# A change to a kernel

A Trainium2 kernel in Tile. Each change is traced through the code before it is run; then its result is given, and at the end why.

## The inputs

From the reference program:

~~~python
D_MODEL = 1024
BATCH = 1
SEQ = 1024
DEPTH = 1
D_MIX = D_MODEL
ATTN_HEADS = 8
ATTN_KV_HEADS = 2
ATTN_HEAD_DIM = 64
ATTN_GROUP = ATTN_HEADS // ATTN_KV_HEADS
WINDOW = 128
BLOCK = 128
N_BUCKETS = 32
MAX_DISTANCE = 128
GDN_HEADS = 4
GDN_HEAD_DIM = 128
CONV_K = 5
CHUNK = 64
N_DIR = 2
D_FF = 4 * D_MODEL
EPS = 1e-6
ATTN_Q = ATTN_HEADS * ATTN_HEAD_DIM
ATTN_KV = ATTN_KV_HEADS * ATTN_HEAD_DIM
GDN_W = GDN_HEADS * GDN_HEAD_DIM
D_IN = ATTN_Q + 2 * ATTN_KV + 4 * GDN_W + 2 * N_DIR * GDN_HEADS
SPLIT_POINTS = (ATTN_Q,
                ATTN_Q + ATTN_KV,
                ATTN_Q + 2 * ATTN_KV,
                ATTN_Q + 2 * ATTN_KV + 3 * GDN_W,
                ATTN_Q + 2 * ATTN_KV + 4 * GDN_W,
                ATTN_Q + 2 * ATTN_KV + 4 * GDN_W + N_DIR * GDN_HEADS)
N_BRANCH = 3
BRANCH_WIDTH = D_MODEL // 2
POOL_WINDOWS = (2, 4, 8, 16)
N_POOL_GROUPS = len(POOL_WINDOWS)
POOL_GROUP = BRANCH_WIDTH // N_POOL_GROUPS
CONV_K_2 = 3
SB_HEAD_DIM = 64
def setup_inputs(seed=0):
    out = dict(first_inputs(seed))
    for name, value in second_inputs(seed + 1).items():
        if name != "x":
            out[name + "_2"] = value
    return out
def setup_inputs(seed=0):
    import zlib
    import numpy as np
    out = dict(_drawn_inputs(seed))
    spreads = {}
    factors = {'norm_mix_w': 2.724,
     'attn_sink': 64.0,
     'gdn_norm_w': 4.465,
     'conv_b_2': 8.0,
     'norm_ffn_w': 8.0}
    for name, (base, spread) in spreads.items():
        noise = np.random.default_rng([zlib.crc32(name.encode()), seed]).standard_normal(out[name].shape)
        drawn = base * np.exp(spread * noise) if base else spread * noise
        out[name] = __import__('jax').numpy.asarray(drawn.astype(out[name].dtype))
    for name, factor in factors.items():
        out[name] = (out[name] * factor).astype(out[name].dtype)
    return out
~~~

## The kernel

This version passes the check below. Parts that the changes do not touch are left out, as marked.

~~~python
from contextlib import ExitStack
import numpy as np
import concourse.bass as bass
import concourse.tile as tile
from concourse import mybir
from concourse._compat import with_exitstack
F32 = mybir.dt.float32
F32R = mybir.dt.float32r
AF = mybir.ActivationFunctionType
ALU = mybir.AluOpType
AX = mybir.AxisListType
PSUM = bass.MemoryType.PSUM
DRAM = bass.MemoryType.DRAM
P = 128
T = 1024
NEG = -1e30
EPS = 1e-6
_BACK = [0, 1, 2, 3, 4, 5, 6, 7, 8, 8, 8, 8] + [9] * 4 + [10] * 7 + [11] * 9 + [12] * 14 + [13] * 18 + [14] * 27 + [15] * 38
def _bucket(rel):
    return _BACK[abs(rel)] + (16 if rel > 0 else 0)
def _constants():
    i = np.arange(P)
# ... lines 23 to 35 left out
    for u in range(512):
        r = u - 255
        if abs(r) <= 128:
            rel[_bucket(r), u] = 1.0
        else:
            rel[32:, u] = NEG
    return {"cst": np.ascontiguousarray(cst), "rel": rel}
@with_exitstack
def tile_hybrid_layers(ctx, tc, a, out):
    nc = tc.nc
    act, dve, gp, pe, sp = nc.scalar, nc.vector, nc.gpsimd, nc.tensor, nc.sync
    dma = sp.dma_start
    put = act.dma_start
    def pool(c, name, bufs=1, **k):
        k.setdefault("reuse_waits", "tile")
        return c.enter_context(tc.tile_pool(name=name, bufs=bufs, **k))
    act.preload_act_table_set("natural_log_exp_and_others")
    cp = pool(ctx, "const")
    sm = pool(ctx, "small", 4)
    wp = pool(ctx, "weights")
    tp = pool(ctx, "tmp", 4)
    pmc = ctx.enter_context(ExitStack())
    pm = [pool(pmc, "pmm", 2, space=PSUM)]
    dr = pool(ctx, "dram", 1, space=DRAM)
    def scratch(name, shape):
        return dr.tile(shape, F32, name=name, tag=name)
    def tmp(tag="t", bufs=3):
        return tp.tile([P, 512], F32, name=tag, tag=tag, bufs=bufs)
    def f32(x):
        return x.bitcast(F32)
    ident = cp.tile([P, P], F32, name="ident")
    dma(ident, a["cst"][:, 0:P])
    cc = cp.tile([P, 4], F32, name="cc")
    dve.memset(cc[:, 0:1], 1.0)
    dve.memset(cc[:, 1:2], 1.28e-10)
    dve.memset(cc[:, 2:3], -0.5)
    dve.memset(cc[:, 3:4], 0.5)
    one, c_gdn, mhalf, phalf = (cc[:, j : j + 1] for j in range(4))
    junk = cp.tile([P, 512], F32, name="junk")
    def split(H, L, src, eng=None):
        act.copy(H, src)
        (eng or dve).tensor_sub(L, src, f32(H))
    busy = [False]
    def weight(src, n=1):
        raw = wp.tile([P, 512], F32, name="raw", tag="raw", bufs=3)
        dma(raw.rearrange("p (k m) -> p k m", k=n), src.rearrange("(k p) m -> p k m", p=P))
        H, L = (wp.tile([P, 512], F32R, name=f"w{q}", tag=f"w{q}", bufs=8) for q in "hl")
        if busy[0]:
            dve.tensor_copy(H, raw)
            gp.tensor_sub(L, raw, f32(H))
        else:
            split(H, L, raw, gp)
        return H, L
    def rows(W, k, c0):
        return weight(W[k * P : (k + 1) * P, c0 : c0 + 512])
    def cols(W, c0, n, K=8):
        g = [weight(W[k * P : (k + n) * P, c0 : c0 + 512 // n], n) for k in range(0, K, n)]
        def tile_of(k, m):
            c = (k % n) * (512 // n) + m * P
            return tuple(x[:, c : c + P] for x in g[k // n])
        return tile_of
    def dense(*args, **kw):
        for _ in dense_parts(*args, **kw):
            pass
    def dense_parts(W, c0, n, acts, epi, K=8, by_half=False):
        g = cols(W, c0, n, K)
        M = 4 // n
        for m, h in [(m, h) for h in range(2) for m in range(M)] if by_half else [(m, h) for m in range(M) for h in range(2)]:
            ps = acc512()
            for k in range(K):
                mm3(ps, g(k, m), acts[k][h], k == 0, k == K - 1)
                if k < K - 1:
                    yield
            epi(m, h, ps)
            yield
    def mm3(ps, A, B, first, last, asl=slice(None), bsl=slice(None)):
        pe.matmul(ps, A[0][:, asl], B[0][:, bsl], start=first, stop=False)
        pe.matmul(ps, A[0][:, asl], B[1][:, bsl], start=False, stop=False)
        pe.matmul(ps, A[1][:, asl], B[0][:, bsl], start=False, stop=last)
    def acc512():
        return pm[0].tile([P, 512], F32, name="mm", tag="mm")
    def sigmoid(s, x):
        act.activation(s, x, AF.Exp, scale=-1.0)
        dve.tensor_scalar(s, s, 1e18, 1.0, op0=ALU.min, op1=ALU.add)
        act.activation(s, s, AF.Ln)
        act.activation(s, s, AF.Exp, scale=-1.0)
    def rstd_of(halves):
        st = sm.tile([P, 8], F32, name="st", tag="st")
        for j in range(2):
            act.activation(junk, halves[j], AF.Square, accum_out=st[:, j : j + 1])
        return rstd_from(st)
    def rstd_from(sums):
        st = sm.tile([P, 8], F32, name="st2", tag="st2")
        dve.tensor_add(st[:, 2:3], sums[:, 0:1], sums[:, 1:2])
        dve.tensor_scalar(st[:, 3:4], st[:, 2:3], 1.0 / T, EPS, op0=ALU.mult, op1=ALU.add)
        gp.tensor_tensor(st[:, 4:5], st[:, 3:4], mhalf, op=ALU.pow)
        return st[:, 4:5]
    def to_units(halves, rs, i, wb, U, banks):
        cs = slice((i % 4) * P, (i % 4) * P + P)
        for j in range(2):
            xs = tmp()
            dve.scalar_tensor_tensor(xs, halves[j], rs, wb[:, 512 * j : 512 * j + 512], op0=ALU.mult, op1=ALU.mult)
            ps = banks[j]
            for q in range(4):
                pe.transpose(ps[:, q * P : q * P + P], xs[:, q * P : q * P + P], ident)
            H, L = (u[:, :, cs] for u in U[i // 4][j])
            pq = ps.rearrange("p (k t) -> p k t", k=4)
            act.copy(H, pq)
            dve.tensor_sub(L, pq, f32(H))
    def units(pl, name):
        return [[(pl.tile([P, 4, 512], F32R, name=f"{name}h", tag=name), pl.tile([P, 4, 512], F32R, name=f"{name}l", tag=name))
                 for _ in range(2)] for _ in range(2)]
    def kts(U, n=8):
        return [[tuple(u[:, k % 4, :] for u in U[h][k // 4]) for h in range(2)] for k in range(n)]
    W1 = a["w_in"][0]
    qa_d, ka_d = scratch("qa_d", [512, T]), scratch("ka_d", [P, T])
    gk_d, gq_d, gv_d = (scratch(f"g{n}_d", [4, P, T]) for n in "kqv")
    zs_d = scratch("zs_d", [512, T])
    at_d = scratch("at_d", [8, P, 4, P])
    line_d, wide_d = scratch("line_d", [8, 512]), scratch("wide_d", [8, P, 512])
    gc_d, eg_d = scratch("gc_d", [64, P]), scratch("eg_d", [64, P])
    kv_d = scratch("kv_d", [8, 2, P, 512])
    e_d = scratch("e_d", [8, 2, P, 512])
    xbq_d = [[scratch(f"{n}{d}_d", [8, 4, P, P]) for d in range(2)] for n in ("inv", "key", "qry")]
    rb = ctx.enter_context(ExitStack())
    mk = pool(rb, "masks")
    gates = pool(rb, "gates")
    masks = mk.tile([P, 5, P], F32, name="masks")
    tri = (masks[:, 0, :], masks[:, 1, :])
    ones = masks[:, 2, :]
    neg = (masks[:, 3, :], masks[:, 4, :])
    G = {n: gates.tile([P, 2, 8, 4], F32, name=f"G{n}", tag=f"G{n}") for n in
         ("gc", "gl", "beta", "eg", "ed", "el", "br")}
    NR = gates.tile([P, 8, 4], F32, name="NR")
    R2 = gates.tile([P, 8, 4], F32, name="R2")
    SS = gates.tile([P, 8, 4], F32, name="SS")
    bc = gates.tile([P, 24], F32, name="bc")
    cw = gates.tile([P, 5, 12], F32, name="cw")
    gnw = gates.tile([P, 1], F32, name="gnw")
    pb = ctx.enter_context(ExitStack())
    pg = pool(pb, "pg", 2, space=PSUM)
    def bank():
        return pg.tile([P, 512], F32, name="g", tag="g")
    def bank2():
        return pg.tile([P, 512], F32, name="g2", tag="g2", bufs=2)
    halves = pg.tile([P, 2, 4, 64], F32, name="gi", tag="gi", bufs=1)
    by_tap = halves.rearrange("p d h c -> p (d h c)")
    def bank3():
        return pg.tile([P, 512], F32, name="g3", tag="g3", bufs=1)
    vap = pool(rb, "va")
    VA = vap.tile([P, 8, 2, 2, 64], F32R, name="VA")
    AB = vap.tile([P, 8, 16], F32, name="AB")
    sx = ctx.enter_context(ExitStack())
    xp = pool(sx, "xn", 8, side="right")
    s1 = ctx.enter_context(ExitStack())
    cvp = pool(s1, "cv", 4)
    ip = pool(s1, "inv", 1)
    up = pool(s1, "up", 2)
    def up_tile(tag, n=1, bufs=None):
        bufs = bufs or 2
        t = up.tile([P, n, 512], F32, name=tag, tag=tag, bufs=bufs)
        return t[:, 0, :] if n == 1 else t
    XU = units(xp, "xn")
    XN = kts(XU)
    wb = ip.tile([P, T], F32, name="wb", tag="U", bufs=2)
    for i in range(8):
        hx = cvp.tile([P, T + 4], F32, name="cv", tag="cv")[:, :T].rearrange("p (j c) -> p j c", j=2) if 0 < i < 5 else up_tile("e", 2)
        hv = [hx[:, j, :] for j in range(2)]
        dma(hx, a["x"][0][i * P : (i + 1) * P, :].rearrange("p (j c) -> p j c", j=2))
        if i == 0:
            dma(wb, a["norm_mix_w"][0].partition_broadcast(P))
        to_units(hv, rstd_of(hv), i, wb, XU, [bank(), bank2()])
    cur = {}
    def conv_epi(seg, dst):
        def epi(m, h, ps):
            if h == 0:
                cv = cvp.tile([P, T + 4], F32, name="cv", tag="cv")
                cur[seg, m] = cv
                gp.memset(cv[:, 0:2], 0.0)
                gp.memset(cv[:, T + 2 : T + 4], 0.0)
            cv = cur[seg, m]
            act.copy(cv[:, 2 + 512 * h : 514 + 512 * h], ps)
            if h == 0:
                return
            for hh in range(2):
                acc, s = (up_tile("tc", bufs=4) for _ in range(2))
                o = 512 * hh
                c = 4 * seg + m
                part = by_tap if seg != 1 or hh else bank3()
                if seg == 1:
                    act.activation(part, cv[:, o : o + 512], AF.Copy, scale=cw[:, 0, c : c + 1])
                else:
                    dve.tensor_scalar(part, cv[:, o : o + 512], cw[:, 0, c : c + 1], None, op0=ALU.mult)
                for t in range(1, 5):
                    dve.scalar_tensor_tensor(acc if t == 4 else part, cv[:, o + t : o + t + 512], cw[:, t, c : c + 1], part,
                                             op0=ALU.mult, op1=ALU.add)
                sigmoid(s, acc)
                gp.tensor_mul(acc, acc, s)
                put(dst[m, :, o : o + 512], acc)
        return epi
    def q_epi(m, h, ps):
        t = tmp()
        act.activation(t, ps, AF.Copy, scale=0.125)
        put(qa_d[m * P : (m + 1) * P, h * 512 : (h + 1) * 512], t)
    def k_epi(m, h, ps):
        t = up_tile("tq")
        act.copy(t, ps)
        put(ka_d[:, h * 512 : (h + 1) * 512], t)
    def kv_epi(m, h, ps):
        if m == 0:
            return k_epi(m, h, ps)
        t = up_tile("tq")
        act.copy(t, ps)
        pt = bank()
        for q in range(4):
            pe.transpose(pt[:, q * P : q * P + P], t[:, q * P : q * P + P], ident)
        v = pt.rearrange("p (i k d) -> p i k d", i=4, k=2)
        H, L = (VA[:, 4 * h : 4 * h + 4, :, s, :] for s in range(2))
        for i in range(4):
            act.copy(H[:, i], v[:, i])
            dve.tensor_sub(L[:, i], v[:, i], f32(H[:, i]))
    def ab_epi(m, h, ps):
        t = up_tile("tq")
        act.copy(t[:32], ps[:32])
        pt = bank()
        for q in range(4):
            pe.transpose(pt[:, q * 32 : q * 32 + 32], t[:32, q * P : q * P + P], ident[:32, :32])
        ab = pt[:, :P].rearrange("p (i s c) -> p i s c", i=4, s=2)
        act.copy(AB[:, 4 * h : 4 * h + 4, :], ab[:, :, 0])
        dve.tensor_add(AB[:, 4 * h : 4 * h + 4, :], AB[:, 4 * h : 4 * h + 4, :], ab[:, :, 1])
    raw = wp.tile([P, 512], F32, name="raw", tag="raw", bufs=3)
    dma(raw[:, 0:P].rearrange("p (k m) -> p k m", k=8), W1[:, 2816:2832].rearrange("(k p) m -> p k m", p=P))
    WAB = wp.tile([P, 512], F32R, name="wh", tag="wh", bufs=8)[:, 0 : 2 * P].rearrange("p (k s m) -> p k s m", k=8, s=2)
    split(WAB[:, :, 0], WAB[:, :, 1], raw[:, 0:P].rearrange("p (k m) -> p k m", k=8), gp)
    cr = tmp()
    dma(cr[:60, 0:P], a["conv_w"][0].rearrange("t (j p) -> (t j) p", p=P))
    ps = bank()
    pe.transpose(ps[:, 0:60], cr[:60, 0:P], ident[:60, :60])
    dve.tensor_copy(cw, ps[:, 0:60].rearrange("p (t j) -> p t j", t=5))
    dma(masks, a["cst"][:, P : 6 * P].rearrange("p (m c) -> p m c", c=P))
    dma(bc[:, 0:8], a["gdn_dt_bias"][0].rearrange("d h -> (d h)").partition_broadcast(P))
    dma(bc[:, 8:16], a["gdn_a_log"][0].rearrange("d h -> (d h)").partition_broadcast(P))
    dma(bc[:, 16:24], a["attn_sink"][0].partition_broadcast(P))
    dma(gnw, a["gdn_norm_w"].rearrange("o p -> p o"))
    for h in range(2):
        ps = acc512()
        for k in range(8):
            for n in range(2):
                pe.matmul(ps[:32], WAB[:, k].rearrange("p s m -> p (s m)"), XN[k][h][n], start=k + n == 0, stop=k + n == 8)
        ab_epi(0, h, ps)
    def project(c0, epi):
        for j in range(2):
            dense(W1, c0 + 256 * j, 2, XN, lambda m, h, ps, j=j: epi(2 * j + m, h, ps))
    A8 = AB[:, :, 0:8].rearrange("p c (d h) -> p d c h", d=2)
    B8 = AB[:, :, 8:16].rearrange("p c (d h) -> p d c h", d=2)
    def b24(c):
        return bc[:, c : c + 8].rearrange("p (d o h) -> p d o h", d=2, o=1).to_broadcast([P, 2, 8, 4])
    w1, w2 = G["ed"], G["el"]
    for d in range(2):
        dve.tensor_tensor(w1[:, d], A8[:, d], b24(0)[:, d], op=ALU.add)
    act.activation(w2, w1, AF.Abs)
    act.activation(w2, w2, AF.Exp, scale=-1.0)
    act.activation(w2, w2, AF.Ln, bias=one)
    dve.scalar_tensor_tensor(w1, w1, 0.0, w2, op0=ALU.max, op1=ALU.add)
    act.activation(bc[:, 8:16], bc[:, 8:16], AF.Exp)
    for d in range(2):
        dve.scalar_tensor_tensor(w1[:, d], w1[:, d], -1.0, b24(8)[:, d], op0=ALU.mult, op1=ALU.mult)
        dve.tensor_copy(w2[:, d], B8[:, d])
    sigmoid(G["beta"], w2)
    ps = bank()
    for d in range(2):
        pe.matmul(ps[:, 32 * d : 32 * d + 32], tri[d], w1[:, d].rearrange("p c h -> p (c h)"), start=True, stop=True)
    pe.matmul(ps[:, 64:128], ones, w1.rearrange("p d c h -> p (d c h)"), start=True, stop=True)
    flat = {n: G[n].rearrange("p d c h -> p (d c h)") for n in G}
    dve.tensor_copy(flat["gc"], ps[:, 0:64])
    dve.tensor_copy(flat["gl"], ps[:, 64:128])
    act.activation(flat["eg"], flat["gc"], AF.Exp)
    dve.tensor_sub(flat["ed"], flat["gl"], flat["gc"])
    act.activation(flat["ed"], flat["ed"], AF.Exp)
    act.activation(flat["el"], flat["gl"], AF.Exp)
    ps = bank()
    pe.transpose(ps[:64, :P], flat["gc"], ident)
    t = up_tile("kt")
    dve.tensor_copy(t[:64, :P], ps[:64, :P])
    put(gc_d, t[:64, :P])
    act.activation(t[:64, P : 2 * P], t[:64, :P], AF.Exp)
    put(eg_d, t[:64, P : 2 * P])
    dve.tensor_scalar(flat["eg"], flat["eg"], -1.0, None, op0=ALU.mult)
    def chunk_of(src, c, tag):
        t = up_tile(tag)
        dma(t.rearrange("p (h c) -> p h c", h=4), src[:, :, c * P : (c + 1) * P].rearrange("h p c -> p h c"))
        return t
    def hs(h):
        return slice(h * P, (h + 1) * P)
    def by_head(x):
        return x.rearrange("p (h c) -> p h c", h=4)
    project(1280, conv_epi(1, gk_d))
    for c in range(8):
        e = up_tile("e", 2)
        g4 = gc_d.rearrange("(d c h) t -> c d (h t)", d=2, c=8)[c]
        dma(e, g4.partition_broadcast(P))
        for d in range(2):
            for h in range(4):
                dve.scalar_tensor_tensor(e[:, d, hs(h)], e[:, d, hs(h)], G["gc"][:, d, c, h : h + 1], neg[d],
                                         op0=ALU.subtract, op1=ALU.min)
            act.activation(e[:, d], e[:, d], AF.Exp)
        put(e_d[c].rearrange("d i j -> i d j"), e)
    z4 = ip.tile([P, P], F32, name="z4")
    dve.tensor_scalar(z4, G["beta"][:, 0, 0, 0:1].to_broadcast([P, P]), 0.0, None, op0=ALU.mult)
    for d in range(2):
        dma(xbq_d[0][d].rearrange("c h i j -> i (c h) j"), z4.unsqueeze(1).to_broadcast([P, 32, P]))
    for c in range(8):
        kT = chunk_of(gk_d, c, "kT")
        ps = bank()
        for h in range(4):
            pe.transpose(ps[:, hs(h)], kT[:, hs(h)], ident)
        kt = up_tile("kt")
        act.copy(kt, ps)
        put(kv_d[c, 0], kt)
        for h in range(4):
            act.activation(junk[:, 0:P], kt[:, hs(h)], AF.Square, accum_out=SS[:, c, h : h + 1])
        dve.tensor_scalar(SS[:, c], SS[:, c], EPS, None, op0=ALU.add)
        dve.reciprocal(R2[:, c], SS[:, c])
        gp.tensor_tensor(NR[:, c], SS[:, c], phalf.to_broadcast([P, 4]), op=ALU.pow)
        for d in range(2):
            dve.tensor_mul(G["br"][:, d, c], G["beta"][:, d, c], R2[:, c])
        kk = bank2()
        for h in range(4):
            pe.matmul(kk[:, hs(h)], kT[:, hs(h)], kT[:, hs(h)], start=True, stop=True)
        e = up_tile("e", 2)
        dma(e, e_d[c].rearrange("d i j -> i d j"))
        b = up_tile("b", 2)
        for d in range(2):
            for h in range(4):
                dve.scalar_tensor_tensor(b[:, d, hs(h)], kk[:, hs(h)], G["br"][:, d, c, h : h + 1], e[:, d, hs(h)],
                                         op0=ALU.mult, op1=ALU.mult)
            put(xbq_d[1][d][c].rearrange("h i j -> i h j"), by_head(b[:, d]))
    for d in range(2):
        U = ip.tile([P, 32, 32], F32, name="U", tag="U", bufs=2)
        X = ip.tile([P, 32, 32], F32, name="X", tag="X", bufs=2)
        M = ip.tile([P, 31, 31], F32, name="M", tag="M", bufs=2)
        for b in range(4):
            r = slice(32 * b, 32 * b + 32)
            dma(U[r], xbq_d[1][d].rearrange("c h i j -> (c h) i j")[:, r, r])
        dve.tensor_scalar(U, U, -1.0, None, op0=ALU.mult)
        gp.memset(X, 0.0)
        gp.memset(X.rearrange("p i j -> p (i j)")[:, 0:1024:33], 1.0)
        for s in range(1, 32):
            i = 31 - s if d == 0 else s
            r = slice(i + 1, 32) if d == 0 else slice(0, i)
            m = M.rearrange("p a b -> p (a b)")[:, : s * s].rearrange("p (a b) -> p a b", a=s)
            dve.tensor_tensor(m, U[:, i, r].unsqueeze(1).to_broadcast([P, s, s]),
                                             X[:, r, r].rearrange("p j c -> p c j"), op=ALU.mult)
            dve.tensor_reduce(X[:, i, r], m, axis=AX.X, op=ALU.add)
        for b in range(4):
            r = slice(32 * b, 32 * b + 32)
            dma(xbq_d[0][d].rearrange("c h i j -> (c h) i j")[:, r, r], X[r])
    dense(W1, 512, 2, XN, kv_epi, by_half=True)
    rbt = tmp()
    dma(rbt[:32, 0:8], a["rel_bias"])
    oh = tmp()
    dma(oh[:32], a["rel"][0:32])
    ps = bank()
    pe.matmul(ps[:8, :], rbt[:32, 0:8], oh[:32], start=True, stop=True)
    ml = tmp()
    dma(ml[:8], a["rel"][32:40])
    dve.tensor_add(ml[:8], ps[:8, :], ml[:8])
    put(line_d, ml[:8])
    dma(wide_d, line_d.unsqueeze(1).to_broadcast([8, P, 512]))
    def z_epi(m, h, ps):
        t = tmp()
        act.copy(t, ps)
        put(zs_d[m * P : (m + 1) * P, h * 512 : (h + 1) * 512], t)
    PV, PQ, PZ, PA = (1792, conv_epi(2, gv_d)), (768, conv_epi(0, gq_d)), (2304, z_epi), (0, q_epi)
    project(*PV)
    for c in (0, 7, 1, 6, 2, 5, 3, 4):
        vT = chunk_of(gv_d, c, "kT")
        ps = bank3()
        for h in range(4):
            pe.transpose(ps[:, hs(h)], vT[:, hs(h)], ident)
        t = up_tile("kt")
        for h in range(4):
            act.activation(t[:, hs(h)], ps[:, hs(h)], AF.Copy, scale=NR[:, c, h : h + 1])
        put(kv_d[c, 1], t)
    project(*PQ)
    for c in (0, 7, 1, 6, 2, 5, 3, 4):
        kT, qT = chunk_of(gk_d, c, "kT"), chunk_of(gq_d, c, "qT")
        ps = bank2()
        for h in range(4):
            pe.matmul(ps[:, hs(h)], kT[:, hs(h)], qT[:, hs(h)], start=True, stop=True)
        e = up_tile("e", 2)
        dma(e, e_d[c].rearrange("d i j -> i d j"))
        for d in range(2):
            for h in range(4):
                dve.scalar_tensor_tensor(e[:, d, hs(h)], ps[:, hs(h)], G["br"][:, d, c, h : h + 1], e[:, d, hs(h)],
                                         op0=ALU.mult, op1=ALU.mult)
            put(xbq_d[2][d][c].rearrange("h i j -> i h j"), by_head(e[:, d]))
    s1.close()
    s2 = ctx.enter_context(ExitStack())
    xb = pool(s2, "xb", 3)
    ut = pool(s2, "ut", 6)
    ld = pool(s2, "ld", 3)
    stp = pool(s2, "state", 4)
    op = pool(s2, "o", 8)
    def ldt(tag="l1", bufs=None):
        return ld.tile([P, 512], F32, name=tag, tag=tag, bufs=bufs)
    def utt():
        return ut.tile([P, 512], F32, name="ut", tag="ut")
    def scaled(eng, o, x, g):
        eng.tensor_tensor(o.rearrange("p (h c) -> p h c", h=4), x.rearrange("p (h c) -> p h c", h=4),
                          g.unsqueeze(2).to_broadcast([P, 4, P]), op=ALU.mult)
    state = [None, None]
    OC = {}
    def chunk(step, d):
        return step if d == 0 else 7 - step
    inv = {}
    def invert(step, d):
        c = chunk(step, d)
        Xt, Bt = (xb.tile([P, 512], F32, name=n, tag=n, bufs=b) for n, b in (("X", XB), ("B", 3)))
        for n, t in enumerate((Xt, Bt)):
            dma(by_head(t), xbq_d[n][d][c].rearrange("h i j -> i h j"))
        X, B = by_head(Xt), by_head(Bt)
        Tt = by_head(utt())
        dve.transpose(Tt, X)
        a, b = d, 1 - d
        def blocks(x, n, q):
            return x.rearrange("p h (r q c) -> p h r q c", q=2, c=n)[:, :, :, q]
        ps = halves[:, d]
        for h in range(4):
            pe.matmul(ps[:, h], B[:, h], blocks(Tt, 32, a)[:, h], start=True, stop=True)
        Qs = by_head(utt())
        gp.memset(blocks(Qs, 32, b), 0.0)
        act.copy(blocks(Qs, 32, a), ps.rearrange("p h (r c) -> p h r c", r=2))
        yield
        p2 = halves[:, d]
        for h in range(4):
            pe.matmul(p2[:, h], Qs[:, h], blocks(X, 32, b)[:, h], start=True, stop=True)
        for n in range(2):
            r = slice(64 * n + 32 * a, 64 * n + 32 * a + 32)
            cs = slice(64 * n + 32 * b, 64 * n + 32 * b + 32)
            dve.tensor_sub(X[r, :, cs], X[r, :, cs], p2[r, :, 32 * n : 32 * n + 32])
            if n == d:
                dve.transpose(Tt[cs, :, r], X[r, :, cs])
        yield
        ra, rb = slice(64 * a, 64 * a + 64), slice(64 * b, 64 * b + 64)
        ps = halves[:, d]
        for h in range(4):
            pe.matmul(ps[:, h], B[:, h], Tt[:, h, ra], start=True, stop=True)
        Qs = by_head(utt())
        gp.memset(Qs[:, :, rb], 0.0)
        act.copy(Qs[:, :, ra], ps)
        yield
        p2 = halves[:, d]
        for h in range(4):
            pe.matmul(p2[:, h], Qs[:, h], X[:, h, rb], start=True, stop=True)
        dve.tensor_sub(X[ra, :, rb], X[ra, :, rb], p2[ra])
        inv[step, d] = X
    def advance(step, d):
        c = chunk(step, d)
        X = inv.pop((step, d))
        KQt = ldt("KQ", KV)
        KQ = by_head(KQt)
        dma(KQ, xbq_d[2][d][c].rearrange("h i j -> i h j"))
        kv = ld.tile([P, 2, 512], F32, name="kv", tag="kv", bufs=KV)
        dma(kv, kv_d[c].rearrange("n i j -> i n j"))
        k, v = kv[:, 0, :], kv[:, 1, :]
        S = state[d]
        if step < 7:
            dve.tensor_mul(G["ed"][:, d, c], G["ed"][:, d, c], G["br"][:, d, c])
            scaled(gp, k, k, G["ed"][:, d, c])
        if S is not None:
            kT, gr, qT = (ldt(n, KV) for n in ("kT", "gr", "qT"))
            dma(by_head(kT), gk_d[:, :, c * P : (c + 1) * P].rearrange("h p c -> p h c"))
            dma(gr, eg_d.rearrange("(d c h) t -> d c (h t)", d=2, c=8)[d, c].partition_broadcast(P))
            dma(by_head(qT), gq_d[:, :, c * P : (c + 1) * P].rearrange("h p c -> p h c"))
# ... lines 511 to 519 left out
        ps = bank2()
# ... lines 521 to 525 left out
        if step < 7:
# ... lines 527 to 529 left out
            S2 = stp.tile([P, 512], F32, name="S", tag="S")
            if S is None:
                dve.tensor_copy(S2, ps)
            else:
                for h in range(4):
                    dve.scalar_tensor_tensor(S2[:, hs(h)], S[:, hs(h)], G["el"][:, d, c, h : h + 1], ps[:, hs(h)],
# ... lines 536 to 538 left out
        ps = bank2()
# ... lines 540 to 543 left out
        if c not in OC:
            OC[c] = op.tile([P, 512], F32, name="oc", tag="oc")
            act.copy(OC[c], ps)
        else:
            dve.tensor_add(OC[c], OC[c], ps)
    def both(stage, step):
        runs = [stage(step, d) for d in range(2)]
        while runs:
            runs = [r for r in runs if next(r, True) is None]
    XB, KV, LOOK = 6, 2, 2
    for t in range(8 + LOOK):
        if t >= LOOK:
            both(advance, t - LOOK)
        if t < 8:
            both(invert, t)
    project(*PA)
    project(*PZ)
    sx.close()
    s3 = ctx.enter_context(ExitStack())
    ap_ = pool(s3, "attn", side="right")
    for kv in range(2):
        bias = ap_.tile([P, 4, 384], F32, name="bias", tag="bias")
        w = wide_d[4 * kv : 4 * kv + 4]
        dma(bias, bass.AP(w.tensor, w.offset + 127, [[511, P], [P * 512, 4], [1, 384]]))
        KH, KL = (ap_.tile([P, T], F32R, name="KH", tag="KH", bufs=2) for _ in range(2))
        KR = ap_.tile([P, 4, 384], F32, name="KR", tag="S", bufs=3).rearrange("p a b -> p (a b)")[:, :T]
# ... lines 570 to 572 left out
        for n in range(8):
            j0, j1 = (P if n == 0 else 0), (256 if n == 7 else 384)
            nk = j1 - j0
            t0 = (n - 1) * P + j0
            R = ap_.tile([P, 512], F32, name="R", tag="R", bufs=1)
# ... lines 578 to 580 left out
            Q = ap_.tile([P, 512], F32R, name="Q", tag="Q", bufs=2)
            act.copy(Q, R)
            gp.tensor_sub(Q[64:], R[64:], f32(Q[64:]))
            st = sm.tile([P, 24], F32, name="sa", tag="sa")
            S = ap_.tile([P, 4, 384], F32, name="S", tag="S", bufs=3)
            for h in range(4):
                ps = acc512()
                pe.matmul(ps[:, :nk], Q[:, hs(h)], KH[:, t0 : t0 + nk], start=True, stop=False)
                pe.matmul(ps[:, :nk], Q[:, hs(h)], KL[:, t0 : t0 + nk], start=False, stop=True)
# ... lines 590 to 601 left out
            if n % 2:
                for h in range(4):
                    act.activation(S[:, h, :nk], S[:, h, :nk], AF.Copy, scale=st[:, 20 + h : 21 + h])
            else:
                gp.tensor_tensor(S[:, :, :nk], S[:, :, :nk], st[:, 20:24].unsqueeze(2).to_broadcast([P, 4, nk]), op=ALU.mult)
            po = bank3()
            nb = nk // P
            for b in range(nb):
# ... lines 610 to 612 left out
                H, L = (ap_.tile([P, 512], F32R, name="PT", tag="PT", bufs=4) for _ in range(2))
# ... lines 614 to 629 left out
    WO = a["w_out"][0]
    Hs = {}
    for n in range(2):
        g = [rows(WO, k, 512 * n) for k in range(4)]
        for i in range(8):
            raw = gu.tile([P, 512], F32, name="ar", tag="ar", bufs=2)
            dma(raw, at_d[i].rearrange("p k q -> p (k q)"))
            u = gu.tile([P, 512], F32R, name="auh", tag="gu"), gu.tile([P, 512], F32R, name="aul", tag="gu")
            split(u[0], u[1], raw)
            ps = acc512()
            for k in range(4):
                mm3(ps, u, g[k], k == 0, k == 3, asl=hs(k))
            xr = tmp()
            dma(xr, a["x"][0][i * P : (i + 1) * P, n * 512 : (n + 1) * 512])
            Hs[i, n] = hp.tile([P, 512], F32, name="h", tag="h")
# ... lines 645 to 647 left out
    for c in order:
        o = OC[c]
        qT = gu.tile([P, 512], F32, name="l1", tag="l1")
        dma(qT.rearrange("p (h c) -> p h c", h=4), gq_d[:, :, c * P : (c + 1) * P].rearrange("h p c -> p h c"))
        zt = gu.tile([P, 512], F32, name="l1", tag="l1")
        dma(zt.rearrange("p (h c) -> p h c", h=4), zs_d[:, c * P : (c + 1) * P].rearrange("(h p) c -> p h c", h=4))
        act.activation(qT, qT, AF.Square, scale=0.128)
        zg = gu.tile([P, 512], F32, name="l1", tag="l1")
        sigmoid(zg, zt)
        gp.tensor_mul(zt, zt, zg)
        s = gu.tile([P, 512], F32, name="l1", tag="l1")
        act.activation(s, o, AF.Square)
        gp.tensor_add(s, s, qT)
        ps = bank()
        pe.matmul(ps, ones, s, start=True, stop=True)
        act.activation(s, ps, AF.Ln, bias=c_gdn, scale=1.0 / P)
# ... lines 664 to 666 left out
        u = gu.tile([P, 512], F32R, name="guh", tag="gu"), gu.tile([P, 512], F32R, name="gul", tag="gu")
        split(u[0], u[1], o)
        for n in range(2):
            ps = acc512()
            for k in range(4):
                mm3(ps, u, g[n][k], k == 0, k == 3, asl=hs(k))
            dve.tensor_add(Hs[c, n], Hs[c, n], ps)
    s4.close()
# ... lines 675 to 688 left out
    def normw(v):
        w = wbp.tile([P, 1024], F32, name="wb", tag="wb")
        dma(w, v.partition_broadcast(P))
        return w
    wb = normw(a["norm_ffn_w"][0])
    HU = units(xup, "u")
    HN = kts(HU)
    for p, i in enumerate(order):
        hv = [Hs[i, 0], Hs[i, 1]]
        to_units(hv, rstd_of(hv), p, wb, HU, [pt.tile([P, 512], F32, name="g", tag="g") for _ in range(2)])
    F1, F2 = a["w_ffn_in"][0], a["w_ffn_out"][0]
    for c in range(8):
        D = {}
        def f1_epi(m, h, ps):
            t = tmp()
            act.activation(t, ps, AF.Relu)
            act.activation(t, t, AF.Square)
            D[m, h] = tuple(hid.tile([P, 512], F32R, name="hid", tag="hid") for _ in range(2))
            split(*D[m, h], t)
        if c == 0:
            dense(F1, 0, 1, HN, f1_epi, by_half=True)
        else:
            for j in range(2):
                dense(F1, 512 * c + 256 * j, 2, HN, lambda m, h, ps, j=j: f1_epi(2 * j + m, h, ps))
        g = [[rows(F2, 4 * c + k, 512 * n) for k in range(4)] for n in range(2)]
        for n, p in [(n, p) for n in range(2) for p in range(8)] if c < 7 else [(n, p) for p in range(8) for n in range(2)]:
            ps = acc512()
            for k in range(4):
                mm3(ps, D[k, p // 4], g[n][k], k == 0, k == 3, asl=hs(p % 4))
            dve.tensor_add(Hs[order[p], n], Hs[order[p], n], ps)
        if c == 6:
            wf = normw(a["norm_final_w"])
    wg = wbp.tile([P, 1024], F32, name="wg", tag="wg")
    dma(wg, a["pre_norm_g_2"][0].partition_broadcast(P))
    HU = units(xup, "u")
    HH = kts(HU)
    for i in order:
# ... lines 726 to 730 left out
        to_units(hv, rstd_of(hv), i, wg, HU, [pt.tile([P, 512], F32, name="g", tag="g") for _ in range(2)])
    BLOCK = [(slice(0, 96), slice(0, 96)), (slice(96, 97), slice(P - 1, P)), (slice(97, P), slice(96, P - 1))]
    g = []
    for k in range(8):
        raw = wp.tile([P, 512], F32, name="raw", tag="raw", bufs=3)
        dma(raw, W2[k * P : (k + 1) * P, 4096:4608])
        g.append(tuple(hid.tile([P, 512], F32R, name="hid", tag="hid") for _ in range(2)))
        split(*g[k], raw, gp)
    for i in order:
        ps = acc512()
        for k in range(8):
            mm3(ps, HH[k][i // 4], g[k], k == 0, k == 7, asl=hs(i % 4))
        t = tmp()
        act.copy(t, ps)
# ... lines 745 to 759 left out
    sm2 = cp2.tile([P, 2, P], F32, name="sm2")
    dma(sm2, a["cst"][:, 6 * P : 8 * P].rearrange("p (m c) -> p m c", c=P))
    upto = cp2.tile([P, P], F32R, name="upto")
    act.copy(upto, sm2[:, 0])
    neg2 = sm2[:, 1]
    cnt = cp2.tile([P, 4, 16], F32, name="cnt")
    dma(cnt, a["cst"][:, 8 * P : 8 * P + 64].rearrange("p (g c) -> p g c", c=16))
    cw2 = cp2.tile([P, 3, 4], F32, name="cw2")
    dma(cw2, a["conv_w_2"][0].rearrange("t (j p) -> p t j", p=P))
    cb2 = cp2.tile([P, 4], F32, name="cb2")
    dma(cb2, a["conv_b_2"][0].rearrange("(j p) -> p j", p=P))
    psc = cp2.tile([P, 4], F32, name="psc")
    dma(psc, a["pool_scale_2"][0].rearrange("(j p) -> p j", p=P))
    def mt(tag="mx", bufs=4):
        return mx.tile([P, 512], F32, name=tag, tag=tag, bufs=bufs)
    pwr = mt()
    dma(pwr.rearrange("p (g d) -> p g d", g=4), a["pool_w_2"][0].rearrange("g c d -> c g d"))
    PW = tuple(cp2.tile([P, 512], F32R, name=f"PW{n}") for n in "hl")
    split(*PW, pwr)
    def s_epi(dst, scale, m0):
        def epi(m, h, ps):
            t = tmp()
            if dst is sk_d:
                for to, fr in BLOCK:
                    act.copy(t.rearrange("p (b c) -> p b c", b=4)[:, :, to], ps.rearrange("p (b c) -> p b c", b=4)[:, :, fr])
            else:
                act.activation(t, ps, AF.Copy, scale=scale)
            put(dst[(m0 + m) * P : (m0 + m + 1) * P, 512 * h : 512 * h + 512], t)
        return epi
# ... lines 789 to 792 left out
    def ct(name, dt=F32, bufs=2):
        return ch.tile([P, 512], dt, name=name, tag=name, bufs=bufs)
    heads, queries = {}, {}
    def prepare(hd, half):
        r = slice(64 * hd, 64 * hd + 64)
        if hd not in heads:
            K = kq.tile([P, T], F32R, name="K", tag="K", bufs=2)
            V = kq.tile([P, 8, 2, 64], F32R, name="V", tag="V", bufs=2)
            heads[hd] = K, V
            for n in range(2):
                c = slice(512 * n, 512 * n + 512)
                R = tmp()
# ... lines 805 to 813 left out
        R = tmp()
        for s in range(2):
            dma(R[64 * s : 64 * s + 64], sq_d[r, 512 * half : 512 * half + 512])
        Q = [kq.tile([P, 512], F32R, name="Q", tag=f"Q{n}", bufs=3) for n in range(2)]
        split(*Q, R, gp)
        queries[hd, half] = Q
    def stream(hd, half):
# ... lines 821 to 824 left out
        N = len(kbs)
        cut = [slice(max(0, P * kb - 512 * half), 512) for kb in kbs]
        st = {}
        def logits(j):
            kb, cs = kbs[j], cut[j]
            l = pl.tile([P, 512], F32, name="l", tag="l")
# ... lines 831 to 844 left out
        def closing(j):
            (u, e), cs = st[j], cut[j]
            if j:
                cp = cut[j - 1]
                dve.tensor_sub(e[96:97, cp], e[96:97, cp], Sb[0][0:1, cp])
            eH, eL = ct("eh", F32R, EB), ct("el", F32R, EB)
            dve.tensor_copy(eH[:, cs], e[:, cs])
            dve.tensor_sub(eL[:, cs], e[:, cs], f32(eH[:, cs]))
            st[j] = u, (eH, eL)
        def sums(j):
            Sb[0] = pS.tile([P, 512], F32, name="S", tag="S")
            for n, x in enumerate(st[j][1]):
                pe.matmul(Sb[0][:, cut[j]], upto, x[:, cut[j]], start=n == 0, stop=n == 1)
        def weights(j):
            u, cs = st[j][0], cut[j]
            dve.tensor_add(u[:, cs], u[:, cs], Sb[0][:, cs])
            act.activation(u[:, cs], u[:, cs], AF.Exp)
            uH, uL = ct("uh", F32R), ct("ul", F32R)
            dve.tensor_copy(uH[:, cs], u[:, cs])
            gp.tensor_sub(uL[:, cs], u[:, cs], f32(uH[:, cs]))
            st[j] = st[j] + ((uH, uL),)
        def values(j):
            for x in st.pop(j)[2]:
                pe.matmul(Ob[:, cut[j]], V[:, kbs[j]].rearrange("p s d -> p (s d)"), x[:, cut[j]], start=False, stop=True,
                          skip_group_check=True)
# ... lines 870 to 873 left out
        for j in range(1, N + 1):
# ... lines 875 to 878 left out
            if j == 2:
                Ob = pO.tile([P, 512], F32, name="O", tag="O")
# ... lines 881 to 891 left out
    FILL, EB = (0, 1), 3
# ... lines 893 to 904 left out
    def gated(ps, y, dst, scale=None):
        x = mt()
        sigmoid(x, ps)
        dve.tensor_mul(x, x, ps)
        if scale is not None:
            dve.scalar_tensor_tensor(x, y, scale, x, op0=ALU.mult, op1=ALU.mult)
        elif y is not None:
            gp.tensor_mul(x, x, y)
        put(dst, x)
    AHEAD, LEAD, SPARE = 8, 24, 24
    ga_d = scratch("ga_d", [AHEAD * P, T])
    def others():
        for q in range(4):
            w, before_, pooled = 2 << q, {}, {}
            def pv_epi(m, h, ps, q=q, w=w, prev=before_, pooled=pooled):
                v = mx.tile([P, 528], F32, name="v", tag="v", bufs=2)
                if h == 0:
                    gp.memset(v[:, 0:16], 0.0)
                else:
                    gp.tensor_copy(v[:, 0:16], prev[0][:, 512:528])
                act.copy(v[:, 16:], ps)
                prev[h] = v
                s, b = v, 1
                while b < w:
                    f = 16 - (w - 2 * b)
                    n = mx.tile([P, 528], F32, name="sums", tag="sums", bufs=2)
# ... lines 931 to 934 left out
                if h == 0:
                    z = sm.tile([P, 16], F32, name="z16", tag="z16")
# ... lines 937 to 939 left out
            def pg_epi(m, h, ps, q=q, pooled=pooled):
                H, L = (mx.tile([P, 512], F32R, name="pool", tag=f"p{n}", bufs=1) for n in "HL")
                split(H, L, pooled[h])
                pp = acc512()
                mm3(pp, PW, (H, L), True, True, asl=hs(q))
                gated(ps, pp, y_d[0][q * P : (q + 1) * P, 512 * h : 512 * h + 512], psc[:, q : q + 1])
            yield from dense_parts(W2, q * P, 4, HH, pv_epi)
            def sg_epi(m, h, ps, q=q):
                gated(ps, None, sg_d[q * P : (q + 1) * P, 512 * h : 512 * h + 512])
            yield from dense_parts(W2, 4608 + q * P, 4, HH, sg_epi)
            yield from dense_parts(W2, 512 + q * P, 4, HH, pg_epi)
        for j in range(4):
            X, Z, Y = {}, {}, {}
            def cx_epi(m, h, ps, X=X):
                X[h] = mt()
                act.copy(X[h], ps)
            def cc_epi(m, h, ps, j=j, X=X, Z=Z, Y=Y):
                z = mx.tile([P, 528], F32, name="z", tag="v", bufs=2)
                if h == 0:
                    gp.memset(z[:, 0:16], 0.0)
                else:
                    gp.tensor_copy(z[:, 0:16], Z[0][:, 512:528])
                Z[h] = z
                dve.tensor_mul(z[:, 16:], ps, X[h])
                y = Y[h] = mt()
                dve.tensor_scalar(y, z[:, 14:526], cw2[:, 0, j : j + 1], cb2[:, j : j + 1], op0=ALU.mult, op1=ALU.add)
                for t in range(1, 3):
                    dve.scalar_tensor_tensor(y, z[:, 14 + t : 526 + t], cw2[:, t, j : j + 1], y, op0=ALU.mult, op1=ALU.add)
            def cb_epi(m, h, ps, Y=Y):
                dve.tensor_mul(Y[h], Y[h], ps)
            def cg_epi(m, h, ps, j=j, Y=Y):
                gated(ps, Y[h], y_d[1][j * P : (j + 1) * P, 512 * h : 512 * h + 512])
# ... lines 972 to 974 left out
            def ga_epi(_, h, ps, m=m):
                x = mt()
                sigmoid(x, ps)
                put(ga_d[m * P : (m + 1) * P, 512 * h : 512 * h + 512], x)
# ... lines 979 to 997 left out
    A = {}
    for n in range(3):
        Y = {}
        for h in range(2):
            for k in range(4):
                raw = gt.tile([P, 512], F32, name="yr", tag="yr", bufs=2)
                dma(raw, y_d[n][k * P : (k + 1) * P, 512 * h : 512 * h + 512])
                if n == 2:
                    raw2 = gt.tile([P, 512], F32, name="yr", tag="yr", bufs=2)
                    dma(raw2, sg_d[k * P : (k + 1) * P, 512 * h : 512 * h + 512])
                    gp.tensor_mul(raw, raw, raw2)
                Y[k, h] = tuple(yp.tile([P, 512], F32R, name="y", tag="y", bufs=20) for _ in range(2))
                split(*Y[k, h], raw)
        for m in range(8):
            ahead = n == 0 and m < AHEAD
            gw = None if ahead else cols(W2, 5120 + 1024 * n + P * m, 4)
            bw = cols(a["w_branch_2"][0][n], P * m, 4, K=4)
            for h in range(2):
                s = gt.tile([P, 512], F32, name="s", tag="s", bufs=4)
                if ahead:
                    dma(s, ga_d[m * P : (m + 1) * P, 512 * h : 512 * h + 512])
                else:
                    ps = acc512()
                    for k in range(8):
                        mm3(ps, gw(k, 0), HH[k][h], k == 0, k == 7)
                    sigmoid(s, ps)
                ps = acc512()
                for k in range(4):
                    mm3(ps, bw(k, 0), Y[k, h], k == 0, k == 3)
                if n == 0:
                    A[m, h] = ac.tile([P, 512], F32, name="a", tag="a")
                    dve.tensor_mul(A[m, h], ps, s)
                else:
                    dve.tensor_mul(s, ps, s)
                    gp.tensor_add(A[m, h], A[m, h], s)
    MU = units(xup, "u")
    MG = kts(MU)
# ... lines 1035 to 1039 left out
    wb = fo.tile([P, 1024], F32, name="wb")
    dma(wb, a["post_norm_g_2"][0].partition_broadcast(P))
    zst = fo.tile([P, 8, 2], F32, name="zst")
    Z = {}
    for n in range(2):
        g = [rows(a["w_out_2"][0], k, 512 * n) for k in range(8)]
        for i in range(8):
            ps = acc512()
            for k in range(8):
                mm3(ps, MG[k][i // 4], g[k], k == 0, k == 7, asl=hs(i % 4))
            act.activation(junk, ps, AF.Square, accum_out=zst[:, i, n : n + 1])
            if n == 0:
                Z[i] = fo.tile([P, 512], F32, name="z", tag="z", bufs=8)
# ... lines 1053 to 1055 left out
            xr = fo.tile([P, 1024], F32, name="xr", tag="xr", bufs=4)
            dma(xr, x2_d[i * P : (i + 1) * P, :])
            for q, eng in ((0, gp), (1, dve)):
                c = slice(512 * q, 512 * q + 512)
                dve.scalar_tensor_tensor(Z[i] if q == 0 else ps, Z[i] if q == 0 else ps, rs, wb[:, c], op0=ALU.mult, op1=ALU.mult)
                eng.tensor_add(xr[:, c], xr[:, c], Z[i] if q == 0 else ps)
                if i == 7:
                    dma(out[0, i * P : (i + 1) * P, c], xr[:, c])
            if i < 7:
                dma(out[0, i * P : (i + 1) * P, :], xr)
_INS = ["x", "norm_mix_w", "w_in", "rel_bias", "attn_sink", "conv_w", "gdn_a_log", "gdn_dt_bias", "gdn_norm_w",
        "w_out", "norm_ffn_w", "w_ffn_in", "w_ffn_out", "norm_final_w", "pre_norm_g_2", "w_in_2", "pool_w_2",
        "pool_scale_2", "conv_w_2", "conv_b_2", "w_branch_2", "w_out_2", "post_norm_g_2"]
def kernel(**inputs):
# ... lines 1070 to 1077 left out
    for name, v in arrays.items():
        aps[name[3:]] = nc.dram_tensor(name, v.shape, mybir.dt.from_np(v.dtype), kind="ExternalInput").ap()
    out = nc.dram_tensor("out_0", (1, T, 1024), F32, kind="ExternalOutput").ap()
# ... lines 1081 to 1085 left out
~~~

## The check

Each version is built for the chip and then run in the instruction-level simulator with its race detector on. The run must end, and the outputs must be finite and agree with the reference within bounds. A version can fail by a data race, a semaphore race, a deadlock, NaN or inf, wrong values, a read of memory that it has not written, or a refusal by the build. The simulator fills memory that was never written with NaN and refuses most reads of bytes that still belong to an earlier tile. Tile gives a tile its slot at its first write; tiles of one tag take their slots in the order in which the code first writes them, while other ready work may be reordered; a deadlock over slots is found when the kernel is built.

## Change 1, to the kernel above

~~~diff
--- before.py
+++ after.py
@@ -198,13 +198,15 @@
     XU = units(xp, "xn")
     XN = kts(XU)
     wb = ip.tile([P, T], F32, name="wb", tag="U", bufs=2)
-    for i in range(8):
-        hx = cvp.tile([P, T + 4], F32, name="cv", tag="cv")[:, :T].rearrange("p (j c) -> p j c", j=2) if 0 < i < 5 else up_tile("e", 2)
+    def first_norm(i):
+        hx = cvp.tile([P, T + 4], F32, name="cv", tag="cv")[:, :T].rearrange("p (j c) -> p j c", j=2) if 0 < i < 4 else up_tile("e", 2)
         hv = [hx[:, j, :] for j in range(2)]
         dma(hx, a["x"][0][i * P : (i + 1) * P, :].rearrange("p (j c) -> p j c", j=2))
         if i == 0:
             dma(wb, a["norm_mix_w"][0].partition_broadcast(P))
         to_units(hv, rstd_of(hv), i, wb, XU, [bank(), bank2()])
+    for i in range(4):
+        first_norm(i)
     cur = {}
     def conv_epi(seg, dst):
         def epi(m, h, ps):
@@ -265,7 +267,7 @@
         dve.tensor_add(AB[:, 4 * h : 4 * h + 4, :], AB[:, 4 * h : 4 * h + 4, :], ab[:, :, 1])
     raw = wp.tile([P, 512], F32, name="raw", tag="raw", bufs=3)
     dma(raw[:, 0:P].rearrange("p (k m) -> p k m", k=8), W1[:, 2816:2832].rearrange("(k p) m -> p k m", p=P))
-    WAB = wp.tile([P, 512], F32R, name="wh", tag="wh", bufs=8)[:, 0 : 2 * P].rearrange("p (k s m) -> p k s m", k=8, s=2)
+    WAB = gates.tile([P, 8, 2, 16], F32R, name="WAB")
     split(WAB[:, :, 0], WAB[:, :, 1], raw[:, 0:P].rearrange("p (k m) -> p k m", k=8), gp)
     cr = tmp()
     dma(cr[:60, 0:P], a["conv_w"][0].rearrange("t (j p) -> (t j) p", p=P))
@@ -277,7 +279,19 @@
     dma(bc[:, 8:16], a["gdn_a_log"][0].rearrange("d h -> (d h)").partition_broadcast(P))
     dma(bc[:, 16:24], a["attn_sink"][0].partition_broadcast(P))
     dma(gnw, a["gdn_norm_w"].rearrange("o p -> p o"))
+    GK = [cols(W1, 1280 + 256 * j, 2) for j in range(2)]
+    k_conv = conv_epi(1, gk_d)
+    def key_part(j, m, h):
+        ps = acc512()
+        for k in range(8):
+            mm3(ps, GK[j](k, m), XN[k][h], k == 0, k == 7)
+        k_conv(2 * j + m, h, ps)
     for h in range(2):
+        if h:
+            for j in range(2):
+                for m in range(2):
+                    key_part(j, m, 0)
+                    first_norm(4 + 2 * j + m)
         ps = acc512()
         for k in range(8):
             for n in range(2):
@@ -329,8 +343,10 @@
         return slice(h * P, (h + 1) * P)
     def by_head(x):
         return x.rearrange("p (h c) -> p h c", h=4)
-    project(1280, conv_epi(1, gk_d))
-    for c in range(8):
+    for j in range(2):
+        for m in range(2):
+            key_part(j, m, 1)
+    def decay(c):
         e = up_tile("e", 2)
         g4 = gc_d.rearrange("(d c h) t -> c d (h t)", d=2, c=8)[c]
         dma(e, g4.partition_broadcast(P))
@@ -340,6 +356,8 @@
                                          op0=ALU.subtract, op1=ALU.min)
             act.activation(e[:, d], e[:, d], AF.Exp)
         put(e_d[c].rearrange("d i j -> i d j"), e)
+        return e
+    decays = {0: decay(0)}
     z4 = ip.tile([P, P], F32, name="z4")
     dve.tensor_scalar(z4, G["beta"][:, 0, 0, 0:1].to_broadcast([P, P]), 0.0, None, op0=ALU.mult)
     for d in range(2):
@@ -362,8 +380,9 @@
         kk = bank2()
         for h in range(4):
             pe.matmul(kk[:, hs(h)], kT[:, hs(h)], kT[:, hs(h)], start=True, stop=True)
-        e = up_tile("e", 2)
-        dma(e, e_d[c].rearrange("d i j -> i d j"))
+        e = decays.pop(c)
+        if c < 7:
+            decays[c + 1] = decay(c + 1)
         b = up_tile("b", 2)
         for d in range(2):
             for h in range(4):
~~~

### Trace

1. The hunks in order.
- Hunk 1: the norm loop becomes `first_norm(i)`. Tag `cv` serves i = 1..3 and tag `e` the rest. Only i = 0..3 run at once.
- Hunk 2: `WAB` moves from a `wh` slot to pool `gates`, shape [P, 8, 2, 16].
- Hunk 3: `GK` holds eight weight pairs. `key_part` is new, and in the h = 1 trip four key parts alternate with `first_norm(4..7)` before the gate matmuls.
- Hunk 4: `project(1280, ...)` becomes four `key_part(j, m, 1)` calls. The decay loop becomes `decay(c)`, with `decays = {0: decay(0)}`.
- Hunk 5: `return e` hands the tile on.
- Hunk 6: the reload from `e_d` goes. `e` comes from `decays.pop(c)`, and `decay(c + 1)` is called before `b` is built.

2. Who writes XU before each read? `to_units` writes `U[i // 4][j]` at columns (i % 4)·128. Rows 0..3 fill all 512 columns of XU[0][0] and XU[0][1]. The h = 0 gate matmuls and `key_part(j, m, 0)` read `XN[k][0]`, which is XU[0] only. `first_norm(4 + 2 * j + m)` gives 4, 5, 6, 7, so XU[1] is full before the h = 1 gate matmuls in code order. `key_part(.., 1)` comes later still. Every read has its writer in front of it.

3. Does `wb` survive? It is allocated in `ip` under tag `U` with two slots, 4096 bytes each, and loaded at i = 0. Its last reader is `first_norm(7)`. The first `U` tile of the inversion takes the other slot and the second waits for wb's release, all of whose readers lie earlier. No wrong tile is read.

4. Tag `cv`, four slots. The norm tiles for i = 1, 2, 3 take slots 0, 1, 2. `k_conv(0, 0)` takes slot 3. `k_conv(1..3, 0)` take slots 0, 1, 2 once norms 1..3 have been read. All four stay live until their h = 1 half, because `cur[seg, m]` is read again there. Does anything ask for a fifth meanwhile? `first_norm(4)` would have under the old `i < 5`; the new condition is `0 < i < 4`, so rows 4..7 use `e`. The next `cv` request is `project(*PV)`, after `key_part(1, 1, 1)`. Four live tiles, four slots.

5. Is the right `cv` continued? `key_part` passes `2 * j + m`: 0, 1, 2, 3. Keys (1, 0)..(1, 3) are distinct. At h = 0 both paddings and columns 2..513 are written; at h = 1 columns 514..1025. The taps read o + t to o + t + 512, at most 512 + 4 + 512 = 1028 = T + 4. `cw` is written before any h = 1 half. The channel index c = 4 + m is as `project` gave it.

6. Weight slots. `cols(W1, 1280 + 256 * j, 2)` makes k = 0, 2, 4, 6, four pairs per j, eight in all. `wh` and `wl` each have bufs=8. Would a ninth live holder stop the build? WAB used to take a `wh` slot; it is now in `gates`, so eight GK tiles fill exactly eight. No `weight` call comes between GK and the last `key_part`; the next is `dense(W1, 512, ...)`, which waits for matmuls already in front of it. `raw` rotates over three slots, each freed by its split, which waits for its load and, for tile n, only for free `wh`/`wl` slots. That closes the cycle question.

7. Index within GK: `tile_of(k, m)` uses c = (k % 2)·256 + m·128, for k = 7, m = 1 giving 384..511, inside 512. `g[7 // 2]` is g[3]. The columns of W1 are 1280 + 256j + 128m, the same as in `project`.

8. WAB in its new home. The [P, 8, 2, 16] tile replaces a view of the same shape. `split` writes `WAB[:, :, 0]` through `act.copy` and `WAB[:, :, 1]` through gp, both in SBUF. The matmul takes `WAB[:, k]` flattened to 32 contiguous columns. The dtype is still F32R. All 256 elements are written before use.

9. Space: 8·2·16·4 = 1024 bytes more per partition in `gates`. The peak while s1 is open, in bytes:
- const 2576; small, from its printed tags, 4·(32 + 32 + 96 + 64) = 896.
- weights 6144 + 32768 = 38912; tmp 6144; masks 2560.
- gates 1792 + 384 + 96 + 240 + 4 + 1024 = 3540; VA and AB 8704.
- xn 65536; cv 4·4112 = 16448.
- inv 8192 + 8192 + 7688 + 512 = 24584.
- up: e 8192, tc 8192, tq 4096, kt 4096, kT 4096, b 8192, qT 4096 = 40960.
The sum is 210860. The Trainium skill's SBUF page leaves about 208 KiB after the descriptor scratch, so about 2,000 bytes remain, less small paddings.

10. The s2 stage adds 18432 + 12288 + 24576 + 8192 + 16384 = 79872 to a base of 128868, or 208740, if the left-out lines of `advance` open no further `ld` tags. Those lines are not visible, so this total stays partly open. Stages after `sx.close()` have the 65536 bytes of xn back on the right; their full totals cannot be formed.

11. PSUM. The tags are mm 2, g 2, g2 2, gi 1, g3 1, eight banks, unchanged. `key_part` uses one `mm` bank, opened with start at k = 0 and closed at k = 7, then evacuated by `act.copy` into cv. `first_norm` uses `g` and `g2`. No accumulation group shares a bank with a transpose. At h = 1, `conv_epi` uses `bank3()` and `by_tap`, alternating by `hh`, with the dependencies tracked on those tiles.

12. The removed reload. Formerly `e` was written by `decay`, stored to `e_d`, and loaded again. Now the stored tile itself is read. Does it hold the same data? For each d, four `scalar_tensor_tensor` and one Exp write all 512 columns, and no later instruction changes the tile before `b` is built: `b[:, d, hs(h)]` is the output and `e` only an input. Same fp32 bits.

13. Tag `e`, two slots. `decay(0)` follows norm tiles 0, 4, 5, 6, 7, all consumed before it. Trip c = 0: e0 live, `decay(1)` takes the other slot. Trip c = 1: e1 live, `decay(2)` needs e0's slot, whose readers are the `put` to `e_d[0]` and the eight `b` operations of trip 0, all ahead. Trip c = 3 is alike with e3 and e4. Trip 7: `if c < 7` stops, and pop(7) finds the entry from trip 6. At most two are live, and the wait never points forward.

14. Could queue order make a cycle? The sync load of e(c+1) waits on `b` of trip c−1, which needs kT(c−1), kk(c−1) and `G["br"]` of c−1, all issued earlier. The load of kT(c+1) sits behind it and is not needed by `b(c−1)`. No loop forms.

15. Is `e_d` complete for the PQ loop? `decay` runs for c = 0..7 and each puts its tile; the load there follows all puts in code and depends on the DRAM tile. `gc_d` is put before `decay(0)` reads it. The names `hs` and `neg` exist before `decay(0)` is called.

16. Weighing. The exact fits are `cv` (4 of 4), `wh`/`wl` (8 of 8) and `e` (2 of 2), and each closes. The riskiest new access is the read of `e` from `decays.pop(c)` after `decay(c + 1)` was issued; `up.tile(..., bufs=2)` closes it. The residual risk is the 1024 bytes in `gates`, with about 2 KiB spare by the s1 sum and one stage partly unseen. The forecast is that the version builds and gives the reference's values.

Verdict before the run: it passes the check (chance of passing: 86 in 100).

### Result

The version passed the check. It also gave the right result on a Trainium2 chip.

## Why change 1 passed

A near version deadlocked:

~~~text
DeadlockException: Deadlock detected!
Tile cv_1603 (needed by I-1604, InstMemset from kernel.py::216) is waiting for a slot of tag 'cv' (without tag= or offset=, a tile's tag is its name) of pool 'cv' (bufs=4); all of that tag's slots are held by cv_373, cv_429, cv_485, cv_541.
Tile wh_318 (needed by I-320, InstTensorCopy from kernel.py::76) is waiting for a slot of tag 'wh' (without tag= or offset=, a tile's tag is its name) of pool 'weights' (bufs=8); all of that tag's slots are held by wh_261, wh_276, wh_282, wh_288, wh_294, wh_300, wh_306, wh_312.
[cut]
~~~

From that version to this one:

~~~diff
--- before.py
+++ after.py
@@ -268,5 +268,5 @@
     raw = wp.tile([P, 512], F32, name="raw", tag="raw", bufs=3)
     dma(raw[:, 0:P].rearrange("p (k m) -> p k m", k=8), W1[:, 2816:2832].rearrange("(k p) m -> p k m", p=P))
-    WAB = wp.tile([P, 512], F32R, name="wh", tag="wh", bufs=8)[:, 0 : 2 * P].rearrange("p (k s m) -> p k s m", k=8, s=2)
+    WAB = gates.tile([P, 8, 2, 16], F32R, name="WAB")
     split(WAB[:, :, 0], WAB[:, :, 1], raw[:, 0:P].rearrange("p (k m) -> p k m", k=8), gp)
     cr = tmp()
~~~

The place most easily broken is tag `wh`, which has `bufs=8`. `GK = [cols(W1, 1280 + 256 * j, 2) for j in range(2)]` makes four pairs per `j`, so eight `wh` tiles. All of them stay live until the `key_part(j, m, 1)` calls. `WAB = gates.tile([P, 8, 2, 16], F32R, name="WAB")` keeps the gate weights out of that tag, so eight tiles meet eight slots.

The near version differs only in that line: WAB was itself a `wh` tile. Its message says `wh_318` waits while `wh_261` and seven others hold all eight slots. Likely `wh_261` is WAB and `wh_318` the last GK tile.

WAB is released only after the gate matmuls of `h = 1`. In code order their `acc512()` tile comes after those of `key_part(1, 0, 0)` and `key_part(1, 1, 0)`, which need the last GK pair. With two `mm` slots first written in code order, the gate matmuls cannot start, so WAB is never freed.

The line `cv_1603` waiting on four held `cv` tiles is likely a consequence. The four are likely the key-convolution tiles, whose second halves come after the stuck gate matmuls in the order of the `mm` tag.

The deciding rule, slots given at first write in code order within a tag, comes from the check's description. That a slot stays held until its tile's last reader is not stated there; it agrees with the message, which lists eight held slots. The message shows the exhausted tag.

The trace in hindsight. The forecast was right, and step 6 decided it: eight GK tiles fill exactly eight slots once WAB is in `gates`.

Step 4 is false where it says of a fifth `cv` request that "`first_norm(4)` would have under the old `i < 5`". When `first_norm(4)` runs, only the tile of `k_conv(0, 0)` must stay live, and norm tiles 1..3 are already releasable.

Step 1 is false in giving `decays = {0: decay(0)}` to hunk 4; it stands in hunk 5.

Step 16 ranks the `e` tiles as riskiest, while the near run shows that `wh` was the tight place.

The sums 210860 and 208740 recount correctly. Step 10 rested on left-out lines of `advance`; the successful build settles that space doubt.

To carry over. When weight tiles are hoisted so that they stay live across other work, count every tile of that tag whose last reader comes later, including a small one borrowed from the same tag, and compare the count with `bufs`.
